# A change to a kernel

A Trainium2 kernel in Tile. Each change is traced through the code before it is run; then its result is given, and at the end why.

## The inputs

From the reference program:

~~~python
D_MODEL = 1024
BATCH = 1
SEQ = 256
DEPTH = 1
GRID_W = 64
CTX_LEN = 256
HEAD_DIM = 64
EPS = 1e-6
A_WIDTH = D_MODEL // 4
A_HEADS = A_WIDTH // HEAD_DIM
A_CHUNK = 128
B_WIDTH = D_MODEL // 2
B_HEADS = B_WIDTH // HEAD_DIM
B_KV_HEADS = 2
B_GROUP = B_HEADS // B_KV_HEADS
B_KV_WIDTH = B_KV_HEADS * HEAD_DIM
Q_BLOCK = 128
ROPE_AXIS_DIM = HEAD_DIM // 2
ROPE_BASE = 10000.0
C_WIDTH = D_MODEL // 4
C_HEADS = C_WIDTH // HEAD_DIM
C_CHUNK = 64
MIX_WIDTH = A_WIDTH + B_WIDTH + C_WIDTH
OFF_B = 2 * A_WIDTH
OFF_KV = OFF_B + B_WIDTH
OFF_C = OFF_KV + 2 * B_KV_WIDTH
OFF_G = OFF_C + 4 * C_WIDTH
IN_WIDTH = OFF_G + C_WIDTH
N_GROUPS = 4
EXPERTS_PER_GROUP = 8
N_EXPERTS = N_GROUPS * EXPERTS_PER_GROUP
TOP_K = 2
D_FF_EXPERT = D_MODEL // 2
MOE_BLOCK = 128
DEPTH_2 = 2
N_MIXERS = 2
N_MLA_LAYERS = (DEPTH_2 + N_MIXERS - 1) // N_MIXERS
N_HYENA_LAYERS = DEPTH_2 // N_MIXERS
MLA_HEADS = 8
Q_LORA = 256
KV_LORA = 128
QK_NOPE = 128
QK_ROPE = 64
QK_HEAD = QK_NOPE + QK_ROPE
def setup_inputs(seed=0):
    out = dict(first_inputs(seed))
    for name, value in second_inputs(seed + 1).items():
        if name != "x":
            out[name + "_2"] = value
    return out
def setup_inputs(seed=0):
    import zlib
    import numpy as np
    out = dict(_drawn_inputs(seed))
    spreads = {}
    factors = {'ctx': 2.843,
     'norm1_w': 5.013,
     'b_s': 6.331,
     'q_norm_w': 8.0,
     'k_norm_w': 8.0,
     'hgrn_norm_w': 8.0,
     'norm2_w': 3.578,
     'b_grp': 8.0,
     'b_exp': 7.807,
     'norm_mix_g_2': 3.288,
     'norm_ffn_g_2': 3.407,
     'mla_q_a_g_2': 8.0,
     'mla_kv_a_g_2': 8.0,
     'mla_q_norm_g_2': 8.0,
     'mla_k_norm_g_2': 8.0,
     'hy_b_in_2': 4.047,
     'hy_conv_b_2': 3.316,
     'hy_f_freq1_2': 8.0,
     'hy_f_freq2_2': 8.0,
     'hy_f_freq3_2': 7.081,
     'moe_bg_2': 8.0,
     'moe_be_2': 8.0}
    for name, (base, spread) in spreads.items():
        noise = np.random.default_rng([zlib.crc32(name.encode()), seed]).standard_normal(out[name].shape)
        drawn = base * np.exp(spread * noise) if base else spread * noise
        out[name] = __import__('jax').numpy.asarray(drawn.astype(out[name].dtype))
    for name, factor in factors.items():
        out[name] = (out[name] * factor).astype(out[name].dtype)
    return out
~~~

## The kernel

This version passes the check below. Parts that the changes do not touch are left out, as marked.

~~~python
from contextlib import ExitStack
import math
import numpy as np
import concourse.bass as bass
from concourse import mybir
from concourse.bass import ds
F32 = mybir.dt.float32
# ... lines 8 to 13 stand in the diff
PSUM = bass.MemoryType.PSUM
ENG = mybir.EngineType
D = 1024
# ... lines 17 to 23 stand in the diff
    def __init__(self, tc, es):
        self.tc, self.nc = tc, tc.nc
        self.n = 0
        self.last = [None] * 3
        self.const = es.enter_context(self.pool("const"))
        self.ps = {}
    def t(self, pool, shape, dt=F32, tag=None, **kw):
        self.n += 1
        tag = tag or f"t{self.n}"
        return pool.tile(shape, dt, tag=tag, name=f"{tag}_{self.n}", **kw)
    def pool(self, name, bufs=1, **kw):
        return self.tc.tile_pool(name=name, bufs=bufs, reuse_waits="tile", **kw)
    def later(self):
        es = ExitStack()
        for i in self.last:
            es.enter_context(self.tc.issue_after(i.ins))
# ... lines 40 to 44 left out
    def held(self):
        self.ahead -= 1
        return self.tc.issue_after(self.newt.ins) if self.newt and self.ahead < 0 else ExitStack()
# ... lines 48 to 50 left out
    def bank(self, name="bank"):
        return self.t(self.ps[name], [P, 512], F32, tag=name)
# ... lines 53 to 56 left out
def make_consts(k):
    nc, c = k.nc, k.const
    jp = k.t(c, [P, P], I32, "jp")
    nc.gpsimd.iota(jp, pattern=[[1, P]], base=0, channel_multiplier=-1)
    k.ident = k.t(c, [P, P], F32, "ident")
    nc.vector.tensor_scalar(k.ident, jp, 0.0, None, op0=ALU.is_equal)
    k.before = k.t(c, [P, P], BF16, "before")
    nc.vector.tensor_scalar(k.before, jp, 0.0, None, op0=ALU.is_gt)
    k.ones_bf = k.t(c, [P, P], BF16, "ones_bf")
    nc.vector.memset(k.ones_bf, 1.0)
    k.io64 = k.t(c, [P, CAP], F32, "io64")
# ... lines 68 to 73 stand in the diff
    (eng_copy or k.nc.scalar.copy)(h, src)
    k.nc.vector.tensor_tensor(l, src, h.bitcast(F32), op=ALU.subtract)
def first_max(k, pool, x, w, down, name):
    nc = k.nc
    n = x.shape[1]
    t = lambda w, tag: k.t(pool, [P, n, w], F32, name + tag)
    m, e, f = t(1, "m"), t(w, "e"), t(1, "f")
    nc.vector.tensor_reduce(m[:, :, 0], x, axis=AX.X, op=ALU.max)
    nc.vector.tensor_tensor(e, x, m.to_broadcast([P, n, w]), op=ALU.is_equal)
    nc.vector.tensor_tensor(e, e, down[:, None, :].to_broadcast([P, n, w]), op=ALU.mult)
    nc.vector.tensor_reduce(f[:, :, 0], e, axis=AX.X, op=ALU.max)
    nc.vector.tensor_tensor(e, e, f.to_broadcast([P, n, w]), op=ALU.is_equal)
    return m, e
class Route:
    def __init__(self, k, pool, NE, EPG, name):
        self.k, self.nc, self.pool, self.NE, self.EPG, self.name = k, k.nc, pool, NE, EPG, name
    def t(self, shape, tag, dt=F32):
        return self.k.t(self.pool, [P] + shape, dt, self.name + tag)
    def choose(self, pl, r, crow):
        k, nc, NE, EPG = self.k, self.nc, self.NE, self.EPG
        NL = NE + EPG
# ... lines 95 to 98 left out
        rows = lg.rearrange("p t g e -> p (t g) e")
        down = k.down[:, 8 - EPG:]
        split = lambda a: a.rearrange("p (t g) e -> p t g e", t=2)
        m1, oh1 = first_max(k, self.pool, rows, EPG, down, self.name + "a")
        l2 = self.t([10, EPG], "l2")
        nc.vector.scalar_tensor_tensor(l2, oh1, -3.0e38, rows, op0=ALU.mult, op1=ALU.add)
# ... lines 105 to 107 left out
        self.v, self.ohs = [m[:, :, 1:, 0] for m in (m1, m2)], [o[:, :, 1:] for o in (oh1, oh2)]
        self.gb = self.goh[:, :, :, None].to_broadcast([P, 2, 4, EPG])
        A, Ab = self.t([2, 4, EPG], "A"), self.t([2, NE], "Ab", BF16)
        nc.vector.tensor_tensor(A, self.ohs[0], self.ohs[1], op=ALU.add)
        nc.vector.tensor_tensor(Ab.rearrange("p t (g e) -> p t g e", g=4), A, self.gb, op=ALU.mult)
        pp = k.bank()
        pos = self.pos = pp[:, :3 * NE].rearrange("p (a e) -> p a e", a=3)
# ... lines 115 to 119 left out
        self.posm = self.t([2, NE], "posm")
        self.done = nc.vector.scalar_tensor_tensor(self.posm, pos[:, :2], 1.0, Ab, op0=ALU.add, op1=ALU.mult)
    def gates(self):
        k, nc, NE, EPG = self.k, self.nc, self.NE, self.EPG
        gx, gs = self.t([2, 4], "gx"), self.t([2, 1], "gs")
        nc.vector.tensor_tensor(gx, self.gl, self.gm.to_broadcast([P, 2, 4]), op=ALU.subtract)
        nc.scalar.activation(gx, gx, AF.Exp)
        nc.vector.tensor_reduce(gs[:, :, 0], gx, axis=AX.X, op=ALU.add)
        d8, d2 = self.t([2, 4], "d8"), self.t([2, 1], "d2")
        nc.vector.tensor_tensor(d8, self.v[1], self.v[0], op=ALU.subtract)
        nc.vector.tensor_tensor(d8, d8, self.goh, op=ALU.mult)
        nc.vector.tensor_reduce(d2[:, :, 0], d8, axis=AX.X, op=ALU.add)
        nc.scalar.activation(d2, d2, AF.Exp)
        den, g1, g2 = self.t([2, 1], "den"), self.t([2, 1], "g1"), self.t([2, 1], "g2")
        nc.vector.scalar_tensor_tensor(den, d2, 1.0, gs, op0=ALU.add, op1=ALU.mult)
# ... lines 135 to 149 stand in the diff
            nc.vector.tensor_scalar(self.flags[:, j], self.pos[:, 2], float(CAP * (j + 1)), None, op0=ALU.is_gt)
        nf = self.t([1], "nf")
        nc.vector.tensor_reduce(nf, self.flags, axis=AX.XY, op=ALU.add)
        self.ni = self.t([1], "ni", I32)
        nc.vector.tensor_copy(self.ni, nf)
    def count(self):
        k, nc, NE = self.k, self.nc, self.NE
        self.key = self.t([3 * NE], "key")
        nc.vector.tensor_scalar(self.key, k.io96[:, :3 * NE], -1.0, float(3 * NE), op0=ALU.mult, op1=ALU.add)
        self.nblk = nc.values_load(self.ni[0:1, 0:1], min_val=0, max_val=7)
def onehot(k, pool, r, g, tag):
    oh = k.t(pool, [P, 2, GE, CAP], F32R, tag)
    for t in range(2):
        k.chosen = k.nc.vector.tensor_tensor(
            oh[:, t], r.posm[:, t, g * GE:(g + 1) * GE, None].to_broadcast([P, GE, CAP]),
# ... lines 165 to 172 stand in the diff
        self.sb = es.enter_context(k.pool(name + "sb", 2))
        self.acc = [[k.acc() for h in range(2)] for t in range(2)]
        self.first = True
        self.xg, self.oh, self.st = {}, {}, {}
    def onehot(self, g, oh=None):
        self.oh[g] = oh or onehot(self.k, self.sb, self.r, g, "oh")
        self.xg[g] = {}
    def gather(self, g, c, oh=None, n=None):
# ... lines 181 to 204 stand in the diff
        g, i = divmod(e, GE)
        return self.xg[g][c][:, i * CAP:(i + 1) * CAP]
    def up_unit(self, e, u, w, x_of=None):
        s = self.state(e)
        if u == 0:
            s["p"] = self.k.bank()
        for j in range(2):
            c = 2 * u + j
            x = x_of(c) if x_of else self.x_of(e, c)
            for a in range(2):
                self.nc.tensor.matmul(s["p"][a * CAP:(a + 1) * CAP, :self.FF], x, w(a, c), start=(c == 0), stop=(c == 7))
    def evac(self, e):
        s = self.state(e)
        s["s"] = self.k.t(self.sb, [P, self.FF], F32, "s")
        self.nc.scalar.activation(s["s"], s["p"][:, :self.FF], AF.Copy)
    def turn(self, e):
        s, k = self.state(e), self.k
        pm = k.bank()
        for c in range(self.FF // P):
            self.nc.tensor.transpose(pm[:, c * P:(c + 1) * P], s["s"][:, c * P:(c + 1) * P], k.ident)
        s["t"] = pm[:, :self.FF].rearrange("p (c a s) -> p c a s", a=2, s=CAP)
    def silu(self, e):
        s = self.state(e)
        s["sg"] = self.k.t(self.sb, [P, self.FF // P, CAP], F32, "sg")
        self.nc.scalar.activation(s["sg"], s["t"][:, :, 0], AF.Silu)
# ... lines 230 to 241 stand in the diff
            nc.tensor.matmul(pm[:, t * W:(t + 1) * W], self.oh[g][:, t, i:i + 2].rearrange("p e s -> p (e s)"),
                             self.r.idg[:, t, :], start=True, stop=True)
        s["slots"] = pm
# ... lines 245 to 259 stand in the diff
            q["d", h] = self.k.bank()
        for i in range(2):
            self.nc.tensor.matmul(q["d", h][i * CAP:(i + 1) * CAP], self.state(2 * p + i)["av"][:, c], w[:, i],
                                  start=(c == 0), stop=(c == nk - 1))
# ... lines 264 to 276 stand in the diff
        s = self.pair(p)
        r = s["rows"]
        for t in range(2):
            for a in range(2):
                self.nc.tensor.matmul(self.acc[t][h], s["sc"][r, t], s["o", h][a][r],
                                      start=(a == 0 and self.first_of[h]), stop=(a == 1), skip_group_check=True)
        self.first_of[h] = False
    first_of = None
    def overflow(self, add):
        k, nc, r, NE = self.k, self.nc, self.r, self.NE
        wide, nck = self.FF == 512, self.FF // P
        r.count()
        with k.tc.If(r.nblk > 0):
            with k.tc.For_i(0, r.nblk, 1):
                T1 = lambda shape, tag, dt=F32: k.t(self.sb, shape, dt, "v" + tag, bufs=1)
                fl = r.flags.rearrange("p j e -> p (j e)")
                key, m = T1([P, 3 * NE], "key"), T1([P, 1], "m")
                nc.vector.tensor_tensor(key, fl, r.key, op=ALU.mult)
                nc.vector.tensor_reduce(m, key, axis=AX.X, op=ALU.max)
                sel = T1([P, 3, NE], "sel")
                nc.vector.tensor_scalar(sel.rearrange("p j e -> p (j e)"), key, m, None, op0=ALU.is_equal)
                nc.vector.tensor_tensor(fl, fl, sel.rearrange("p j e -> p (j e)"), op=ALU.subtract)
                ohe, sj, base = T1([P, NE], "ohe"), T1([P, 3], "sj"), T1([P, 1], "base")
                nc.vector.tensor_reduce(ohe, sel.rearrange("p j e -> p e j"), axis=AX.X, op=ALU.add)
                nc.vector.tensor_reduce(sj, sel, axis=AX.X, op=ALU.add)
                sj2, sj3 = T1([P, 3], "sj2"), T1([P, NE], "sj3")
                nc.vector.tensor_scalar(sj2, k.io96[:, 1:4], float(CAP), None, op0=ALU.mult)
                nc.vector.tensor_tensor(sj2, sj2, sj, op=ALU.mult)
                nc.vector.tensor_reduce(base, sj2, axis=AX.X, op=ALU.add)
                ef, ei = T1([P, 1], "ef"), T1([P, 1], "ei", I32)
                nc.vector.tensor_tensor(sj3, ohe, k.io96[:, :NE], op=ALU.mult)
                nc.vector.tensor_reduce(ef, sj3, axis=AX.X, op=ALU.add)
                nc.vector.tensor_copy(ei, ef)
                ereg = nc.values_load(ei[0:1, 0:1], engines=[ENG.SP], min_val=0, max_val=NE - 1)
                pe, p1 = T1([P, 2, NE], "pe"), T1([P, 2], "p1")
                nc.vector.tensor_tensor(pe, r.posm, ohe[:, None, :].to_broadcast([P, 2, NE]), op=ALU.mult)
                nc.vector.tensor_reduce(p1, pe, axis=AX.X, op=ALU.add)
                nc.vector.tensor_scalar(p1, p1, base, None, op0=ALU.subtract)
                oh = k.t(self.sb, [P, 2, 1, CAP], F32R, "oh")
                for t in range(2):
                    nc.vector.tensor_scalar(oh[:, t, 0], k.io64, p1[:, t:t + 1], None, op0=ALU.is_equal)
                e, g = "v", "v"
                self.xg[g] = {}
                self.st.pop(e, None)
                s = self.state(e)
                for c in range(8):
                    self.gather(g, c, oh, 1)
                    self.gathered(g, c, 1)
                x_of = lambda c: self.xg[g][c]
                def units(kind, u):
                    w = k.t(self.vpool, [P, 2, 512], F32, "vw", bufs=2)
# ... lines 328 to 332 left out
                        w = lambda a, c: w2[a][:, c % 2]
                    else:
                        w1 = units("g", u)
                        w = lambda a, c: w1[:, c % 2, a * 256:(a + 1) * 256]
                    self.up_unit(e, u, w, x_of)
                self.evac(e)
# ... lines 339 to 356 stand in the diff
                    out = q["d", h] = k.bank()
                    for u in range(nck // 2):
                        w = units("d", 2 * h + u if wide else h)
                        for i in range(2):
                            nc.tensor.matmul(out[r64], s["av"][:, 2 * u + i], w[:, i], start=(u == i == 0),
                                             stop=(2 * u + 2 == nck and i == 1))
# ... lines 363 to 367 left out
    def start(self, oh):
        self.onehot(0, oh)
# ... lines 370 to 372 left out
    def run(self):
        k, NE = self.k, self.NE
        self.first_of = [True, True]
        wide = self.FF == 512
        nck = self.FF // P
        seq = []
        for i in range(NE + 2):
            if i < NE:
                seq += [("g", i, u) for u in range(4)]
            for h in ([i % 2] if wide else [0, 1][:2 - i % 2 * 2]) if i >= 2 else []:
                seq += [("d", (i - 2) // 2, h * nck + u) for u in range(nck)]
        at = {}
        where = {x: n for n, x in enumerate(seq)}
        def add(n, f, *a):
            at.setdefault(n, []).append((f, a))
        for e in range(NE):
            n = where["g", e, 3]
            last = e == NE - 1
            add(n, self.evac, e)
            m = n + (0 if last else 2)
# ... lines 393 to 399 stand in the diff
                    d = where["d", e // 2, h * nck + nck - 1]
# ... lines 401 to 410 stand in the diff
            if kind == "d":
                self.down_unit(e, *divmod(u, nck), nck, self.load(kind, e, u))
            else:
                self.up_unit(e, u, self.load(kind, e, u))
            for f, a in at.pop(n, []):
# ... lines 416 to 423 left out
def offsets(spec):
    at, o = 0, {}
    for n, w in spec:
        o[n] = slice(at, at + w)
# ... lines 428 to 431 left out
def packed(g, invf):
# ... lines 433 to 444 left out
    rows = [g["q_norm_w"], g["k_norm_w"], g["hgrn_norm_w"], g["mla_q_norm_g_2"][:, P:], g["mla_k_norm_g_2"][:, P:],
            g["b_grp"], np.full((1, 4), -3.0e38, f32), g["b_exp"]]
    for l in range(2):
        rows += [g["moe_bg_2"][l:l + 1], g["moe_be_2"][l:l + 1]]
    r["v_rows"] = np.concatenate(rows + [invf], 1)
    routers = np.concatenate([g["w_grp"][0], np.zeros((D, 4), f32), g["w_exp"][0]] + [g[n][l] for l in range(2) for n in ("moe_wg_2", "moe_we_2")], 1)
# ... lines 451 to 476 left out
def host_consts():
# ... lines 478 to 482 left out
    ang = np.stack([row[:, None] * inv, col[:, None] * inv], axis=1).astype(f32)
# ... lines 484 to 491 left out
        same = (u // m) == (s // m)
# ... lines 493 to 502 left out
class Stream:
    def __init__(self, k, es, name, slots, size=2048, side="right", homes=None, once=()):
        self.k, self.name, self.size = k, name, size
        self.dma = k.nc.sync.dma_start
        self.homes = homes or [es.enter_context(k.pool(name, slots, side=side))]
        self.once, self.depth = list(once), slots
        self.items, self.idx, self.views = [], {}, {}
        self.next = 0
# ... lines 511 to 516 left out
    def add(self, key, fn):
        self.idx[key] = len(self.items)
        self.items.append((key, fn))
# ... lines 520 to 524 left out
    def get(self, key):
        self.upto(self.idx[key] + self.depth)
# ... lines 527 to 537 left out
    def pairs(self, *key):
        got, m = {}, self.size // 1024
        def pair(u):
            h, i = divmod(u, m)
            if h not in got:
                got[h] = self.get(key + (h,))
            return got[h][:, 2 * i:2 * i + 2]
        return pair
# ... lines 546 to 553 left out
def newton(k, pool, ssq, n, w, name):
# ... lines 555 to 561 left out
        at = 0
# ... lines 563 to 570 left out
    if w == 2:
# ... lines 572 to 576 left out
        for n, f in enumerate((1.0, 1.0, last)):
# ... lines 578 to 587 left out
def rms_rows(k, pool, x, name):
# ... lines 589 to 593 left out
    return newton(k, pool, (ssq[:, 0], ssq[:, 1]), D, 2, name)
def turned(k, pool, x, scale, shift, name, n=8, bank="bank"):
    hT = [k.t(pool, [P, n, T], F32R, name + a) for a in "hl"]
    for c in range(n):
        turn(k, pool, hT, x, c, None if scale is None else scale[:, c:c + 1], None if shift is None else shift[:, c:c + 1], bank)
    return hT
def turn(k, pool, hT, x, c, scale=None, shift=None, bank="bank"):
# ... lines 601 to 605 left out
    if shift is not None:
        v = k.t(pool, [P, T], F32, "hTv", bufs=2)
        nc.scalar.activation(v, pt[:, :T], AF.Identity, scale=scale, bias=shift)
        nc.vector.tensor_copy(h, v)
        k.turned = nc.vector.tensor_tensor(l, v, h.bitcast(F32), op=ALU.subtract)
    elif scale is not None:
        nc.scalar.activation(h, pt[:, :T], AF.Copy, scale=scale)
        k.turned = nc.vector.scalar_tensor_tensor(l, pt[:, :T], scale, h.bitcast(F32), op0=ALU.mult, op1=ALU.subtract)
    else:
        nc.scalar.activation(h, pt[:, :T], AF.Copy)
        k.turned = nc.vector.tensor_tensor(l, pt[:, :T], h.bitcast(F32), op=ALU.subtract)
def parts_of(k, pool, w):
# ... lines 618 to 620 left out
    k.last[0] = k.nc.scalar.activation(wh[:, :, :n], w, AF.Copy)
    with k.held():
        k.last[1] = k.nc.vector.tensor_tensor(wl[:, :, :n], w, wh[:, :, :n].bitcast(F32), op=ALU.subtract)
    return wh, wl
def dense(k, pool, jobs, w, KT=8, units=None):
    for u in range(KT // 2) if units is None else units:
        wh, wl = parts_of(k, pool, w(u))
        for out, xT, t, c0, n in jobs:
            for j in range(2):
                kt = 2 * u + j
                xh, xl = xT[0][:, kt, t * P:(t + 1) * P], xT[1][:, kt, t * P:(t + 1) * P]
                for a, (x, y) in enumerate(((xh, wh), (xl, wh), (xh, wl))):
# ... lines 633 to 641 left out
def rows_out(k, pool, cols, name):
    nc, n = k.nc, cols.shape[1]
    d = k.tc.dram_tile([n, P], F32, name=name)
# ... lines 645 to 650 left out
def row_in(k, pool, d, i, name):
    o = k.t(pool, [P, D], F32, name)
    k.nc.gpsimd.dma_start(o, d[i:i + 1].broadcast_to([P, D]))
    return o
def moe_prep(k, pool, l, g, ada, wr, br):
# ... lines 656 to 660 left out
    for c in range(8):
        nc.tensor.matmul(pt[:, :NL], ada[:, 24 + c:25 + c].to_broadcast([P, P]), wr[:, c], start=(c == 0), stop=(c == 7))
    crow = k.t(k.const, [P, NL], F32, f"crow{l}")
    nc.vector.tensor_tensor(crow, pt[:, :NL], br, op=ALU.add)
    return dict(s=cols[:, 8:16], crow=crow, rows=rows_out(k, pool, cols, f"mrows{l}"), wr=wr)
def cond_pads(k, cs):
# ... lines 667 to 672 left out
    nc.vector.tensor_reduce(k.pick, k.ident.rearrange("p (j a) -> p a j", a=32)[:, 0:2], axis=AX.X, op=ALU.add)
# ... lines 674 to 705 left out
class Block1:
    def __init__(self, k, I, xres):
        self.k, self.nc, self.I, self.x = k, k.nc, I, xres
        self.out = {}
    def first_loads(self, S):
        nc, I = self.nc, self.I
# ... lines 712 to 718 left out
        k, nc, I = self.k, self.nc, self.I
# ... lines 720 to 742 left out
    def hidden(self):
        k, nc = self.k, self.nc
        n1 = k.col("norm1_w")
        s1, sc = k.t(self.pa, [P, 8], F32, "s1"), k.t(self.pa, [P, 8], F32, "sc")
# ... lines 747 to 772 left out
    def mlp(self, z):
# ... lines 774 to 782 left out
        nc.vector.tensor_reduce(ss.rearrange("p (t h) -> p t h", t=2), sq.rearrange("p t (h d) -> p t h d", h=4),
                                axis=AX.X, op=ALU.add)
# ... lines 785 to 788 left out
        pm = k.bank()
# ... lines 790 to 852 left out
    def attn_head(self, t, h):
        k, nc = self.k, self.nc
        b, kv = 64 * (h % 2), h // 4
        sc = k.bank("sc")
        nc.tensor.matmul(sc, self.qT[b:b + 64, h // 2, t * P:(t + 1) * P], self.kT[b:b + 64, kv], start=True, stop=True)
        m = k.t(self.pm, [P, 1], F32, "am", bufs=3)
        nc.vector.tensor_reduce(m, sc, axis=AX.X, op=ALU.max, negate=True)
        nc.vector.tensor_scalar(m, m, 0.125, None, op0=ALU.mult)
        e, s = k.t(self.pm, [P, 512], F32, "ae", bufs=3), k.t(self.pm, [P, 1], F32, "as", bufs=3)
        nc.scalar.activation(e, sc, AF.Exp, bias=m, scale=0.125, accum_out=s)
# ... lines 863 to 940 left out
        for X, off in ((XS, 0), (XT, 896)):
# ... lines 942 to 977 left out
    def rec_scores(self, c, v):
# ... lines 979 to 983 left out
        for t in range(2):
            st = k.t(self.pm, [P, 2, P], F32, f"st{t}", bufs=1)
            for levels in ((0, 1, 2, 3), (4, 5, 6, 8)):
# ... lines 987 to 992 left out
                for i, l in enumerate(levels):
                    for h in range(2):
                        pv = pgs[h][:, i * P:(i + 1) * P]
# ... lines 996 to 1027 left out
        nc.vector.tensor_reduce(ss, sq, axis=AX.X, op=ALU.add)
# ... lines 1029 to 1038 left out
        nc.gpsimd.iota(a, pattern=[[1, P]], base=0, channel_multiplier=0)
        nc.gpsimd.iota(b, pattern=[[0, P]], base=0, channel_multiplier=1)
# ... lines 1041 to 1058 left out
def host_consts2():
# ... lines 1060 to 1063 left out
    sg = (-1.0) ** f
# ... lines 1065 to 1084 left out
class Block2:
    def __init__(self, k, I, x):
        self.k, self.nc, self.I, self.x = k, k.nc, I, x
        self.out = [None, None]
    def loads(self, tmp):
        k, nc, I = self.k, self.nc, self.I
# ... lines 1091 to 1158 left out
    def rotate(self, pool, out, x, n, t, which):
        k, nc = self.k, self.nc
        xg = k.t(pool, [P, 8, 64], F32, "rg")[:, :n]
# ... lines 1162 to 1215 left out
    def mla_keys(self, pool, pw, pq, w):
# ... lines 1217 to 1219 left out
        for u in range(2):
            wh, wl = parts_of(k, pw, w[:, 2 * u:2 * u + 2])
            for j in range(2):
                for t in range(2):
# ... lines 1224 to 1227 left out
                    av = acc.rearrange("p (h a d) -> p h a d", h=2, a=2)
# ... lines 1229 to 1241 left out
    def mla_attend(self, pool, i):
        k, nc = self.k, self.nc
        scale = 192.0 ** -0.5
# ... lines 1245 to 1247 left out
        for t in range(2):
            sc = k.bank("sc")
# ... lines 1250 to 1273 left out
        oh, ol = (a[:, 2 * i:2 * i + 2].rearrange("p h t -> p (h t)") for a in self.oT)
        nc.scalar.activation(oh, acc, AF.Copy)
        nc.vector.tensor_tensor(ol, acc, oh.bitcast(F32), op=ALU.subtract)
# ... lines 1277 to 1282 left out
    def project_out(self, pool):
        for h in range(2):
            residual(self.k, pool, self.x, self.out[h], self.g1, h)
    def filter_first(self, pool):
        k, nc, I = self.k, self.nc, self.I
# ... lines 1288 to 1298 left out
        for l in range(3):
# ... lines 1300 to 1302 left out
            nc.scalar.activation(a, pt[:64, :T], AF.Identity, scale=fv[:, 2 * l + 1:2 * l + 2], bias=fb[:, l:l + 1])
# ... lines 1304 to 1306 left out
    def filter_spectrum(self, pool, o, c, scratch):
# ... lines 1308 to 1316 left out
        nc.vector.tensor_tensor(hd, pt.rearrange("p (d t) -> p d t", d=2), dec[:, None, :].to_broadcast([P, 2, T]), op=ALU.mult)
        s, d = (k.t(pool, [P, T], F32, "f" + n) for n in "sd")
        ss, r = (k.t(pool, [P, 2], F32, "f" + n) for n in ("ss", "rr"))
        for i, junk in enumerate((s, d)):
# ... lines 1321 to 1327 left out
        nc.vector.scalar_tensor_tensor(d, hd[:, 0], r[:, 0:1], hd[:, 1], op0=ALU.mult, op1=ALU.subtract)
        yield
        pt = k.fbank()
        for n, src in enumerate((s, d)):
# ... lines 1332 to 1352 left out
    def hyena_proj(self, pool, pw, w, j, out):
        k, nc = self.k, self.nc
        acc = [k.acc() for _ in range(4)]
        for u in range(4):
            wh, wl = parts_of(k, pw, w(u))
            for i in range(4):
                for jj in range(2):
                    kt = 2 * u + jj
                    for a, (x, y) in enumerate(((0, wh), (1, wh), (0, wl))):
                        nc.tensor.matmul(acc[i][:, :T], y[:, jj, i * P:(i + 1) * P], self.hT[x][:, kt],
                                         start=(kt == 0 and a == 0), stop=(kt == 7 and a == 2))
        for i in range(4):
# ... lines 1365 to 1370 left out
            nc.scalar.activation(a, up[:, 1:T + 1], AF.Identity, scale=self.cw[:, 1, c:c + 1], bias=self.cb[:, c:c + 1])
# ... lines 1372 to 1374 left out
    def long_conv(self, pool, K, zT, gate, out):
        k, nc = self.k, self.nc
        z = k.t(pool, [P, 2, 512], F32, "z", bufs=1)
        for n, op in enumerate((ALU.add, ALU.subtract)):
# ... lines 1379 to 1384 left out
        Y = k.t(pool, [P, 2, 2, 512], F32, "Y", bufs=1)
        for f in range(2):
# ... lines 1387 to 1392 left out
            Yf = [Y[:, f, n].rearrange("p (c d) -> p c d", c=4) for n in range(2)]
# ... lines 1394 to 1398 left out
            nc.vector.tensor_tensor(Yf[1], Yf[1], b, op=ALU.subtract)
        for i in range(0, 4, 2):
            pt = k.bank()
            for ii in range(2):
                for n in range(2):
                    for f in range(2):
                        nc.tensor.matmul(pt[:, (2 * n + ii) * P:(2 * n + ii + 1) * P], Y[:, f, n, (i + ii) * P:(i + ii + 1) * P],
                                         self.unfold[:, f, n], start=(f == 0), stop=(f == 1))
            c = slice(i, i + 2)
# ... lines 1408 to 1412 left out
            nc.vector.tensor_tensor(y[:, :, P:][:, :, ::-1], e, o, op=ALU.subtract)
# ... lines 1414 to 1418 left out
def ffn_in(k, tmp, rp, x, M):
    nc = k.nc
    r = rms_rows(k, rp, x, "rx")
# ... lines 1422 to 1424 left out
    for c in range(8):
# ... lines 1426 to 1432 left out
        else:
            nc.scalar.activation(xT[:, c], pt, AF.Copy, scale=M["s"][:, c:c + 1])
# ... lines 1435 to 1438 left out
def ffn_rows(k, tmp, x, r, srow, shrow, h2h):
    nc = k.nc
    hs = []
    for t in range(2):
        h = k.t(tmp, [P, D], F32, "h2", bufs=2)
# ... lines 1444 to 1446 left out
        nc.scalar.activation(h2h[:, t], h, AF.Copy)
# ... lines 1448 to 1465 left out
class Phase:
    def __init__(self, k, es):
        self.k, self.es = k, es
    def __call__(self, name, bufs=1, es=None, side="left"):
        return (es or self.es).enter_context(self.k.pool(name, bufs, side=side))
# ... lines 1471 to 1511 left out
def moe_phase(k, I, x, l, M, after=None, store=None):
    nc, tc = k.nc, k.tc
    NE, FF = (32, 512) if l is None else (16, 256)
    pre = "m1" if l is None else f"n{l}"
    with ExitStack() as es:
        ph = Phase(k, es)
        k.psum(es, fill=1, acc=4, bank=3)
        hp = ph(pre + "h")
# ... lines 1520 to 1522 left out
        else:
            S = Stream(k, es, "ring", RINGS[pre], 4096)
# ... lines 1525 to 1527 left out
        def load(kind, e, u):
# ... lines 1529 to 1535 left out
        def fetch(w, kind, e, u):
# ... lines 1537 to 1539 left out
            elif l is None:
                src = I["w13"][ds(e, 1), u // 2][:, :, "gu".index(kind), u % 2 * 2:u % 2 * 2 + 2]
            elif kind == "d":
                src = I["moe_w_down_2"][l, ds(e, 1), u]
            else:
                src = I["moe_w_in"][l, ds(e, 1)][:, :, 2 * u:2 * u + 2]
            nc.sync.dma_start(w, src.rearrange("a p c f -> p (a c) f"))
        h2h, h2l = k.t(hp, [P, 2, D], F32R, "h2h"), k.t(hp, [P, 2, D], F32R, "h2l")
        with ExitStack() as e1:
            if l is None:
# ... lines 1550 to 1555 stand in the diff
            hs = ffn_rows(k, tmp, x, r, srow, shrow, h2h)
            R.choose(pl, r, M["crow"])
            oh = onehot(k, hp, R, 0, "oh0")
            with tc.issue_after(k.chosen.ins):
                last = k.rowed
                for t in range(2):
                    i = (nc.gpsimd if t in LOP else nc.vector).tensor_tensor(h2l[:, t], hs[t], h2h[:, t].bitcast(F32), op=ALU.subtract)
                    if t in LOP:
                        last = i
# ... lines 1565 to 1571 stand in the diff
            with tc.issue_after(m.gathers.ins):
                R.gates()
            with (tc.manual_schedule() if str(l) in MAN else ExitStack()):
                m.run()
            if after:
                with tc.issue_after(m.ready.ins), tc.issue_after(last.ins), ExitStack() as e2:
                    after(ph("pl", 2, es=e2))
# ... lines 1579 to 1584 stand in the diff
                    if store:
                        store(h)
            add()
            m.overflow(add)
            k.newt = None
def block1(k, I, x, b2, prep):
    b = Block1(k, I, x)
    nc = k.nc
    with ExitStack() as es:
        ph = Phase(k, es)
        ep = es.enter_context(ExitStack())
        k.psum(ep, bank=4, acc=4)
# ... lines 1597 to 1625 left out
        k.psum(ep, bank=3, acc=4, fill=1)
        fill = [(None, j) for j in range(4, 12)] + [(0, j) for j in range(NA0)]
        def filler(pe):
# ... lines 1629 to 1634 left out
            elif j >= 9:
# ... lines 1636 to 1647 left out
        b.pm = ph("pm", es=eg)
# ... lines 1649 to 1667 left out
        def p4():
            out, oc = wi(4)
            V["v"], V["vc"] = b.keep(out, "v", 0, 256, nc.scalar.copy), b.keep(oc, "vc", 0, 256, nc.scalar.copy)
            b.sg = b.keep(out, "sg", 256, 256, act(AF.Silu))
        def p1():
            b.attn_q(b.pm, wi(1)[0])
# ... lines 1674 to 1681 left out
        steps = {"r": lambda: rec.pop(0)(), "0": p0, "1": p1, "2": p2, "3": p3, "4": p4, "h": hw,
                 "c": lambda: b.ctx_state(V["clf"], V["ckk"], V["vc"]), "k": lambda: b.attn_keys(b.pm, *V["kv"]),
# ... lines 1684 to 1689 left out
        k.psum(ep, bank=2, po=1, ao=1, sc=2, pt=1, fill=1)
        b.pm = ph("pa2")
# ... lines 1692 to 1696 left out
        def parts(n):
            if n == 0:
                b.yT = [k.t(b.phc, [P, 8, T], F32R, "hcT" + a) for a in "hl"]
                b.g1 = row_in(k, b.pm, b.g1d, 0, "g1row")
# ... lines 1701 to 1710 left out
        for n in PLAN:
            if n == "|":
                ep.close()
                k.psum(ep, pt=2, sc=2, out=2, ao=2)
# ... lines 1715 to 1720 left out
        for h in range(2):
            residual(k, b.pm, b.x, b.out[h], b.g1, h)
    k.last_fill = SB.last
    return b
def mla(k, I, x, b2, prep):
    nc, tc = k.nc, k.tc
    with ExitStack() as es:
        ph = Phase(k, es)
        ep = es.enter_context(ExitStack())
        k.psum(ep, bank=3, acc=4, fill=1)
# ... lines 1731 to 1752 left out
        def filler(pe):
# ... lines 1754 to 1757 left out
            elif l == 0 and j >= 9:
# ... lines 1759 to 1767 left out
        with ExitStack() as e2:
            pm, pw = ph("pm", es=e2), ph("pw", 2, es=e2)
            b2.mla_latent(pm, pm, pw, SA.pairs("wd", 0))
# ... lines 1771 to 1773 left out
        with ExitStack() as e2:
            pm, pw = ph("pm", es=e2), ph("pw", 2, es=e2)
            b2.mla_queries(pm, pw, pq, [lambda j=j: SA.get(("uq", j)) for j in range(3)])
            assert fillers() == "k"
            b2.mla_keys(pm, pw, pq, SA.get("ukv"))
# ... lines 1779 to 1783 left out
        k.psum(ep, bank=2, sc=2, pv=1, out=2, fill=1)
# ... lines 1785 to 1790 left out
        b2.project(pw, wo[1], b2.oT, 1, range(4), "sc")
        b2.g1 = row_in(k, pp, b2.g1d, 0, "g1row")
# ... lines 1793 to 1795 left out
def hyena(k, I, x, b2, prep):
    nc = k.nc
    with ExitStack() as es:
# ... lines 1799 to 1813 left out
        def filler(pe):
            j = fill.pop(0)
            b2.ada(1, j, pf, SB, pe)
            if j == 5:
                b2.g1 = row_in(k, pg, rows_out(k, pf, k.ada[1][:, 16:24], "g1b"), 0, "g1row")
            elif j >= 9:
# ... lines 1820 to 1834 left out
        X = {}
        def proj(j):
            o, h = divmod(j, 2)
            X[o, h] = k.t(px, [P, 4, T], F32, f"x{o}", bufs=2)
            b2.hyena_proj(pi, pw, SA.pairs("hi", j), j, X[o, h])
        def conv(o, h):
            z, gate = (X[2, h], X[0, h]) if o == 0 else (X[0, h], X[1, h])
            b2.long_conv(pz, K[o, h], z, gate, gate)
            spectra(4)
        def out(u):
            if u == 0:
                b2.out = [[k.acc() for _ in range(2)] for _ in range(2)]
            y = [k.t(pz, [P, 4, T], F32R, "z"), k.t(pz, [P, 4, T], F32R, "Y")]
            hilo(k, y[0], y[1], X[1, u], lambda o, i: nc.scalar.activation(o, i, AF.Copy))
            for h in range(2):
                w = SA.get(("ho", h, u))
                for c in range(0, 4, 2):
                    wp = parts_of(k, pw, w[:, c:c + 2])
                    for t in range(2):
                        for i in range(2):
                            for a, (x, v) in enumerate(((0, 0), (1, 0), (0, 1))):
# ... lines 1856 to 1887 left out
def body(tc, I, out):
    nc = tc.nc
    with ExitStack() as es:
# ... lines 1891 to 1899 left out
        def rows(m, name, pool, ada, j, *args):
# ... lines 1901 to 1922 left out
        moe_phase(k, I, x, 1, M[1], store=store)
# ... lines 1924 to 1928 left out
    arrays, I = {}, {}
# ... lines 1930 to 1932 left out
        I[name] = nc.dram_tensor(f"in_{name}_dram", a.shape, mybir.dt.from_np(a.dtype), kind="ExternalInput").ap()
# ... lines 1934 to 1938 left out
~~~

## The check

Each version is built for the chip and then run in the instruction-level simulator with its race detector on. The run must end, and the outputs must be finite and agree with the reference within bounds. A version can fail by a data race, a semaphore race, a deadlock, NaN or inf, wrong values, a read of memory that it has not written, or a refusal by the build. The simulator fills memory that was never written with NaN and refuses most reads of bytes that still belong to an earlier tile. Tile gives a tile its slot at its first write; tiles of one tag take their slots in the order in which the code first writes them, while other ready work may be reordered; a deadlock over slots is found when the kernel is built.

## Change 1, to the kernel above

~~~diff
--- before.py
+++ after.py
@@ -8,6 +8,7 @@
 F32R = mybir.dt.float32r
 BF16 = mybir.dt.bfloat16
 I32 = mybir.dt.int32
+U32 = mybir.dt.uint32
 AF = mybir.ActivationFunctionType
 ALU = mybir.AluOpType
 AX = mybir.AxisListType
@@ -17,7 +18,7 @@
 T = 256
 P = 128
 CAP = 64
-GE = 4
+GE = 8
 BIG = 1.0e30
 XG = 8
 class Ctx:
@@ -68,6 +69,8 @@
     nc.gpsimd.iota(k.io64, pattern=[[1, CAP]], base=1, channel_multiplier=0, allow_small_or_imprecise_dtypes=True)
     k.io96 = k.t(c, [P, 96], F32, "io96")
     nc.gpsimd.iota(k.io96, pattern=[[1, 96]], base=0, channel_multiplier=0, allow_small_or_imprecise_dtypes=True)
+    k.place = k.t(c, [P, 2, 2], F32, "place")
+    nc.gpsimd.iota(k.place, pattern=[[T, 2], [P, 2]], base=1, channel_multiplier=1, allow_small_or_imprecise_dtypes=True)
     k.down = k.t(c, [P, 8], F32, "down")
     nc.vector.tensor_scalar(k.down, k.io96[:, :8], -1.0, 8.0, op0=ALU.mult, op1=ALU.add)
 def hilo(k, h, l, src, eng_copy=None):
@@ -135,15 +138,19 @@
         nc.vector.reciprocal(g1, den)
         nc.vector.tensor_tensor(g2, g1, d2, op=ALU.mult)
         G, G2 = self.t([2, NE], "G"), self.t([2, NE], "G2")
-        for o, oh, g in ((G, self.ohs[0], g1), (G2, self.ohs[1], g2)):
+        H, H2 = self.t([2, NE], "H"), self.t([2, NE], "H2")
+        for n, (o, q, oh, g) in enumerate(((G, H, self.ohs[0], g1), (G2, H2, self.ohs[1], g2))):
             nc.vector.tensor_tensor(o.rearrange("p t (g e) -> p t g e", e=EPG), oh, self.gb, op=ALU.mult)
+            nc.vector.tensor_tensor(q, o, k.place[:, n, :, None].to_broadcast([P, 2, NE]), op=ALU.mult)
             nc.vector.tensor_tensor(o, o, g.to_broadcast([P, 2, NE]), op=ALU.mult)
         nc.vector.tensor_tensor(G, G, G2, op=ALU.add)
-        idg = self.t([2, P + 2 * NE], "idg", F32R)
+        idg = self.t([2, P + 4 * NE], "idg", F32R)
         nc.vector.tensor_copy(idg[:, :, :P], k.ident[:, None, :].to_broadcast([P, 2, P]))
-        gv = idg[:, :, P:].rearrange("p t (e a) -> p t e a", a=2)
-        nc.vector.tensor_copy(gv[:, :, :, 0], G)
-        nc.vector.tensor_tensor(gv[:, :, :, 1], G, gv[:, :, :, 0].bitcast(F32), op=ALU.subtract)
+        self.info = gv = idg[:, :, P:].rearrange("p t (e a) -> p t e a", a=4)
+        nc.vector.tensor_tensor(gv[:, :, :, 0], H, H2, op=ALU.add)
+        nc.vector.tensor_copy(gv[:, :, :, 1], G)
+        nc.vector.tensor_tensor(gv[:, :, :, 2], G, gv[:, :, :, 1].bitcast(F32), op=ALU.subtract)
+        nc.vector.tensor_tensor(gv[:, :, :, 3], H, H, op=ALU.subtract)
         self.idg = idg
         self.flags = self.t([3, NE], "flags")
         for j in range(3):
@@ -165,8 +172,9 @@
             k.io64[:, None, :].to_broadcast([P, GE, CAP]), op=ALU.is_equal)
     return oh
 class Moe:
-    def __init__(self, k, es, name, r, h2h, h2l, load, NE, FF):
+    def __init__(self, k, es, name, r, h2h, h2l, load, NE, FF, Y):
         self.k, self.nc, self.r = k, k.nc, r
+        self.Y, self.ND = Y, NE // 2 - (1 if FF == 512 else 2)
         self.h2h, self.h2l = h2h, h2l
         self.load = load
         self.NE, self.FF, self.name = NE, FF, name
@@ -181,24 +189,17 @@
         k, nc = self.k, self.nc
         n = n or GE
         oh = self.oh[g] if oh is None else oh
-        N = n * CAP
-        o = c % 2 * 256
-        if o == 0:
-            self.gp = k.bank()
+        self.gp = k.bank()[:, :n * CAP]
         for a, h in enumerate((self.h2h, self.h2l)):
             for t in range(2):
-                i = nc.tensor.matmul(self.gp[:, o:o + N], h[:, t, c * P:(c + 1) * P],
+                i = nc.tensor.matmul(self.gp, h[:, t, c * P:(c + 1) * P],
                                      oh[:, t], start=(a == t == 0), stop=(a == t == 1))
         return i
     def gathered(self, g, c, n=None):
         k, nc = self.k, self.nc
         n = n or GE
-        if c % 2 == 0:
-            return
-        xg = k.t(self.sb, [P, 2, n * CAP], F32, "xg", bufs=XG)
-        self.gathers = nc.scalar.activation(xg, self.gp.rearrange("p (a s) -> p a s", a=2)[:, :, :n * CAP], AF.Copy)
-        for j in range(2):
-            self.xg[g][c - 1 + j] = xg[:, j]
+        xg = self.xg[g][c] = k.t(self.sb, [P, n * CAP], F32, "xg", bufs=XG)
+        self.gathers = nc.scalar.activation(xg, self.gp, AF.Copy)
     def state(self, e):
         return self.st.setdefault(e, {})
     def x_of(self, e, c):
@@ -230,12 +231,12 @@
     def act(self, e):
         s = self.state(e)
         s["av"] = self.k.t(self.sb, [P, self.FF // P, CAP], F32, "a", bufs=3)
-        self.nc.vector.tensor_tensor(s["av"], s["t"][:, :, 1], s["sg"], op=ALU.mult)
+        self.acted = self.nc.vector.tensor_tensor(s["av"], s["t"][:, :, 1], s["sg"], op=ALU.mult)
     def pair(self, p):
         return self.st.setdefault(("pair", p), {})
     def slots(self, p):
         k, nc, s = self.k, self.nc, self.pair(p)
-        W = P + 2 * self.NE
+        W = P + 4 * self.NE
         pm = k.bank()
         g, i = divmod(2 * p, GE)
         for t in range(2):
@@ -245,15 +246,42 @@
     def slots_out(self, p):
         k, nc, s = self.k, self.nc, self.pair(p)
         pm = s["slots"]
-        W = P + 2 * self.NE
-        sc = k.t(self.sb, [P, 2, P], F32R, "sc")
+        W = P + 4 * self.NE
+        sc = k.t(self.sb, [P, 2, P], F32R, "sc", bufs=self.NE // 2 - self.ND)
         pv = pm[:, :2 * W].rearrange("p (t w) -> p t w", t=2)
         nc.scalar.activation(sc, pv[:, :, :P], AF.Copy)
         gt = k.t(self.sb, [P, 1], F32, "gt")
         for i in range(2):
-            rows, c = slice(i * CAP, (i + 1) * CAP), P + 4 * p + 2 * i
+            rows, c = slice(i * CAP, (i + 1) * CAP), P + 4 * (2 * p + i) + 1
             nc.vector.tensor_reduce(gt[rows], pv[rows, :, c:c + 2], axis=AX.XY, op=ALU.add)
         s["sc"], s["gt"], s["rows"] = sc, gt, slice(0, P)
+    def places(self, g):
+        k, nc = self.k, self.nc
+        n = GE // 2
+        pm = k.bank()
+        for j in range(n):
+            e = g * GE + 2 * j
+            for t in range(2):
+                nc.tensor.matmul(pm[:, 8 * j:8 * j + 8], self.oh[g][:, t, 2 * j:2 * j + 2].rearrange("p e s -> p (e s)"),
+                                 self.r.info[:, t, e:e + 2].rearrange("p e a -> p (e a)"), start=(t == 0), stop=(t == 1))
+        pv = pm[:, :8 * n].rearrange("p (j i a) -> p i j a", i=2, a=4)
+        gt, idx, z = k.t(self.sb, [P, n], F32, "gts"), k.t(self.sb, [P, n], U32, "idx"), k.t(self.sb, [P, n], F32, "free", bufs=1)
+        for i in range(2):
+            r = slice(i * CAP, (i + 1) * CAP)
+            nc.vector.tensor_reduce(gt[r], pv[r, i, :, 1:3], axis=AX.X, op=ALU.add)
+            nc.vector.tensor_scalar(z[r], pv[r, i, :, 0], 0.0, 4096.0, op0=ALU.is_equal, op1=ALU.mult)
+            nc.vector.scalar_tensor_tensor(idx[r], pv[r, i, :, 0], -1.0, z[r], op0=ALU.add, op1=ALU.add)
+        for j in range(n):
+            s = self.pair(g * n + j)
+            s["gt"], s["idx"] = gt[:, j:j + 1], idx[:, j:j + 1]
+    def out_rows(self, p, h):
+        k, nc, s = self.k, self.nc, self.pair(p)
+        if h == 0:
+            s["y"] = k.t(self.sb, [P, D], F32, "y")
+        nc.scalar.activation(s["y"][:, h * 512:(h + 1) * 512], s["d", h], AF.Copy, scale=s["gt"])
+        if h:
+            self.sent = nc.gpsimd.indirect_dma_start(self.Y, bass.IndirectOffsetOnAxis(ap=s["idx"], axis=0), s["y"], None,
+                                                     bounds_check=2 * T - 1, oob_is_err=False)
     def down_unit(self, p, h, c, nk, w):
         q = self.pair(p)
         if c == 0:
@@ -264,13 +292,14 @@
     def out_hi(self, p, h):
         s, k, nc = self.pair(p), self.k, self.nc
         r = s["rows"]
-        oh = k.t(self.sb, [P, 512], F32R, "o_h")
+        s["ot"] = k.t(self.sb, [P, D], F32R, "y")
+        oh = s["ot"][:, :512]
         nc.scalar.activation(oh[r], s["d", h][r], AF.Copy, scale=s["gt"][r])
         s["oh", h] = oh
     def out_lo(self, p, h):
         s, k, nc = self.pair(p), self.k, self.nc
         oh, r = s["oh", h], s["rows"]
-        ol = k.t(self.sb, [P, 512], F32R, "o_l")
+        ol = s["ot"][:, 512:]
         nc.vector.scalar_tensor_tensor(ol[r], s["d", h][r], s["gt"][r], oh[r].bitcast(F32), op0=ALU.mult, op1=ALU.subtract)
         s["o", h] = (oh, ol)
     def scatter(self, p, h):
@@ -339,18 +368,18 @@
                 self.turn(e)
                 self.silu(e)
                 self.act(e)
-                W = P + 2 * NE
+                W = P + 4 * NE
                 q = self.pair(e)
                 r64 = q["rows"] = slice(0, CAP)
                 pm = k.bank()
                 for t in range(2):
                     nc.tensor.matmul(pm[r64, t * W:(t + 1) * W], oh[:, t, 0], r.idg[:, t, :], start=True, stop=True)
                 pv = pm[r64, :2 * W].rearrange("p (t w) -> p t w", t=2)
-                q["sc"] = k.t(self.sb, [P, 2, P], F32R, "sc")
+                q["sc"] = k.t(self.sb, [P, 2, P], F32R, "sc", bufs=self.NE // 2 - self.ND)
                 nc.scalar.activation(q["sc"][r64], pv[:, :, :P], AF.Copy)
                 gx, q["gt"] = T1([CAP, 2, NE, 2], "gx"), k.t(self.sb, [P, 1], F32, "gt")
                 for t in range(2):
-                    nc.vector.tensor_tensor(gx[:, t], pv[:, t, P:].rearrange("p (e a) -> p e a", a=2),
+                    nc.vector.tensor_tensor(gx[:, t], pv[:, t, P:].rearrange("p (e a) -> p e a", a=4)[:, :, 1:3],
                                             ohe[r64, :, None].to_broadcast([CAP, NE, 2]), op=ALU.mult)
                 nc.vector.tensor_reduce(q["gt"][r64], gx.rearrange("p t e a -> p (t e a)"), axis=AX.X, op=ALU.add)
                 for h in range(2):
@@ -393,7 +422,10 @@
             add(m, self.turn, e)
             add(m, self.silu, e)
             add(m, self.act, e)
-            if e % 2 == 0:
+            if e % 2 == 0 and e // 2 < self.ND:
+                for h in range(2):
+                    add(where["d", e // 2, h * nck + nck - 1], self.out_rows, e // 2, h)
+            elif e % 2 == 0:
                 add(n - 1, self.slots, e // 2)
                 add(n, self.slots_out, e // 2)
                 for h in range(2):
@@ -401,10 +433,12 @@
                     add(d, self.out_hi, e // 2, h)
                     add(d, self.out_lo, e // 2, h)
                     add(d + 2, self.scatter, e // 2, h)
+        for g in range(NE // GE):
+            add(where["g", g * GE + 1, 1], self.places, g)
         for g in range(1, NE // GE):
             add(where["g", g * GE - 3, 0], self.onehot, g)
-            for c in range(8):
-                n = where["g", g * GE - 2 + c // 4, c % 4]
+            for c, u in enumerate((1, 1, 2, 2, 3, 4, 4, 5)):
+                n = where["g", g * GE - 1, 0] + u
                 add(n, self.gather, g, c)
                 add(n, self.gathered, g, c)
         for n, (kind, e, u) in enumerate(seq):
@@ -1550,6 +1584,11 @@
                 k.t(ph("pad", es=e1), [P, PAD * 256], F32, "pad")
             rp = ph(pre + "r", es=e1, side="left" if l is None else "right")
             tmp = ph(pre + "t", es=e1)
+            Y = tc.dram_tile([2 * T, D], F32, name=pre + "Y")
+            zero = k.t(rp, [P, D], F32, "zero")
+            nc.gpsimd.memset(zero, 0.0)
+            for c in range(2 * T // P):
+                nc.gpsimd.dma_start(Y[c * P:(c + 1) * P], zero)
             shrow, srow = (row_in(k, rp, M["rows"], i, n) for i, n in enumerate(("shrow", "srow")))
             pl, r = ffn_in(k, tmp, rp if l is None else tmp, x, M)
             R = Route(k, hp, NE, NE // 4, pre)
@@ -1565,7 +1604,7 @@
                     else:
                         low = i
         with ExitStack() as e1:
-            m = Moe(k, e1, pre, R, h2h, h2l, load, NE, FF)
+            m = Moe(k, e1, pre, R, h2h, h2l, load, NE, FF, Y)
             m.fetch = fetch
             m.low = low
             m.start(oh)
@@ -1579,6 +1618,14 @@
             op = m.vpool = ph(pre + "o", es=e1)
             with tc.issue_after(last.ins):
                 g2 = row_in(k, op, M["g2"], 0, "g2row")
+            for h, t in ((0, 0), (0, 1), (1, 0), (1, 1)):
+                y, c = k.t(op, [P, 2, 512], F32, "vw", bufs=2), slice(h * 512, (h + 1) * 512)
+                with tc.issue_after(m.sent.ins):
+                    nc.gpsimd.dma_start(y, Y.rearrange("(c t p) d -> t p c d", c=2, p=P)[t][:, :, c])
+                with tc.issue_after(m.acted.ins):
+                    nc.vector.tensor_tensor(y[:, 0], y[:, 0], y[:, 1], op=ALU.add)
+                    nc.vector.tensor_tensor(y[:, 0], y[:, 0], g2[:, c], op=ALU.mult)
+                    nc.vector.tensor_tensor(x[:, t, c], x[:, t, c], y[:, 0], op=ALU.add)
             def add():
                 for h in range(2):
                     residual(k, op, x, [m.acc[t][h] for t in range(2)], g2, h)
~~~

### Trace

1. The diff in order.
 - `U32` is added and `GE` goes from 4 to 8.
 - `k.place` [P,2,2] is added.
 - `gates` adds tags H and H2, makes idg P+4*NE wide, and adds the `info` view.
 - `Moe` takes `Y` and sets `ND`.
 - `gather`/`gathered` use one bank and one xg tile per c.
 - `acted` is kept.
 - slots/slots_out use the new W and the new sc bufs.
 - New `places` adds tags gts, idx, free. New `out_rows` adds tag y and an indirect DMA.
 - out_hi/out_lo share tag y.
 - Overflow gets the new W and columns 1:3.
 - `run` gets a new timetable.
 - `Y` (DRAM, [512,1024]) is zeroed and then read back through tag vw.

2. Row numbers. `place` with `pattern=[[T, 2], [P, 2]], base=1, channel_multiplier=1` gives 256n+128t+p+1, so 1..512. H is that number times the one-hot of choice n. Are H and H2 ever both nonzero for one expert? `l2` pushes the first choice down by 3e38, so the two choices differ and H+H2 is a single number. The index range 0..511 covers each (choice, token) once, so no row repeats inside one scatter.

3. Info columns: 0 number, 1 gate high, 2 gate low, 3 `H - H` = 0. All four are written before `places` reads them, so nothing is unwritten. Integers up to 512 survive F32R rounding. Width: NE=32 gives W=256 and 2W=512, exactly a bank. NE=16 gives W=192, 384 in all.

4. slots_out: c = P+4(2p+i)+1, taking c:c+2, is columns 1 and 2 of expert 2p+i. Overflow takes `[:, :, 1:3]` into gx [CAP,2,NE,2]. Both match.

5. gather: `k.bank()[:, :n * CAP]` has 512 columns, one full bank, N=512. Each group runs a=t=0 start to a=t=1 stop. With n=1 it has 64 columns and `x_of` returns xg[g][c], [P,64]. Shapes agree.

6. xg slots: XG=8 and a group now needs 8, so c of group g takes the slot of c in group g-1. Is that slot's last reader always earlier in code? Let s = where["g",7,0]; unit u reads c=2u,2u+1.
 - c=0,1 are gathered at s+1, after units 0 and 1.
 - c=2,3 at s+2, after unit 1.
 - c=4 at s+3, after unit 2.
 - c=5,6 at s+4 and c=7 at s+5, after unit 3.
 Are they early enough for expert 8? Wide: i=7 has four d units, so g(8,0) is s+8. Narrow: odd i has none, so g(8,0)=s+4 reads c=0,1, s+5 reads 2,3, s+6 reads 4,5 and s+7 reads 6,7. Each was gathered strictly earlier. The same holds at 15 and 23.

7. Banks, bufs 3. Wide i=7: P7 is live with short gather banks, and evac(7) stands before gather 4 at s+3. At s+5 D, the turn bank and gather 7 are live, three. Narrow s+5 has P8, turn(7), gather 7: three. At g(1,1): P1, turn(0), places(0): three. Would strict rotation block G2 behind P7? In the old order P2 was followed by a gather bank, a slots bank and a second gather bank before evac(2), a fourth allocation while P2 was live. That needs slots taken from whichever is free, which fits the described free pool. No cycle follows.

8. `places` matmuls: column group 8j, start at t=0, stop at t=1, then the next j. The Trainium skill's PSUM page says a start clears the whole bank's bits but not data. Group j is complete by then, so later clearing costs nothing. Output rows 64i.. of pair j hold expert 2j+i, and `"p (j i a) -> p i j a"` picks that diagonal block.

9. Vector operands in `places`: the reduce gives [64,4]; tensor_scalar reads PSUM only; scalar_tensor_tensor has one PSUM and one SBUF tensor. A free slot has number 0, z=4096, idx=4095. A used slot has idx=number-1. Both partition halves of gt, z and idx are written, and U32 never sees a negative value.

10. Indirect DMA: gpsimd issues it, SBUF y to DRAM Y, `bounds_check=2 * T - 1, oob_is_err=False`, so 4095 is dropped. The y tile gets columns 0..511 at h=0 and 512..1023 at h=1; D banks are written on all 128 partitions by both i. First use: pair 0's out_rows is at d(0,3), i=2, after places(0) at g(1,1). Last pair 14 is in group 3, whose places run at e=25.

11. gts/idx live ranges: group g-1's last out_rows is at i=8g+1 in the wide case, after places(g). Two groups live, bufs 2. Group g-2 is finished by then. oh: group 0 is in hp, and onehot(3) at e=21 reuses group 1's slot, last read by places(1) at e=9 and its gathers before e=8. Closed.

12. Tail pairs: ND=15 (wide) leaves pair 15; ND=6 leaves 6 and 7. `first_of` starts True, so the first scatter into acc carries start, now at pair 15 or 6. sc bufs 1 and 2 equal the number of such pairs. Tag y: for pair 6, scatter(6,0) at d+2 is registered before out_hi(6,1) at the same position, so two slots suffice. slots_out overwrites the gt from `places` later, with an equal value.

13. Y ordering. Zero DMAs, scatters and reads are all Tile accesses on Y, so completion waits come from its tracking. The skill's DMA page says one queue does not order dependent DMAs; those tracked waits do. A row for an overflowed token stays zero, and overflow adds that token through acc, so it counts once.

14. Read-back: `"(c t p) d -> t p c d"` matches 256c+128t+p. Four vw tiles in two slots: the third DMA waits for the first tile's vector ops, which sit after `acted`. Does `acted` of expert 31 need anything behind that DMA? Pair 15 uses no gpsimd in printed lines; no cycle. x gains (y0+y1)*g2, then acc*g2.

15. Space: oh +2048*2, oh0 +2048, idg +512, H/H2 +512 (wide), sc -1024, zero +4096; y 8192 replaces o_h/o_l 8192. Around 10 KiB, though zero lives in the earlier, closed `e1`. The ring sizes and PAD are in left-out lines, so the total cannot be formed.

16. Weighing: no printed line gives a fault. The riskiest new access is the scatter into Y with its index; it is closed by the `4096.0` term with `bounds_check` and by Y being zeroed first. Remaining doubt is SBUF space and how the builder takes a strided [P,1] index on a DRAM tile. The forecast is a pass.

Verdict before the run: it passes the check (chance of passing: 76 in 100).

### Result

The version passed the check.

## Why change 1 passed

A near version deadlocked:

~~~text
DeadlockException: Deadlock detected!
Tile vw_1819_7962 (needed by I-7963, InstDMACopy from kernel.py::1622) is waiting for a slot of tag 'vw' of pool 'n0o' (bufs=2); all of that tag's slots are held by vw_1817_7952, vw_1818_7957.
Tile sc_1798_7860 (needed by I-7861, InstActivation from kernel.py::252) is waiting for a slot of tag 'sc' of pool 'n0sb' (bufs=1); all of that tag's slots are held by sc_1781_7781.
Tile bank_1805_7880 (needed by I-7881, InstMatmult from kernel.py::288) is waiting for a slot of tag 'bank' of pool 'psbank' (bufs=3); all of that tag's slots are held by bank_1796_7851, bank_1800_7865, bank_1802_7873.
[cut]
~~~

From that version to this one (the hunks that bear on the fault; one other is left out):

~~~diff
--- before.py
+++ after.py
@@ -248,5 +248,5 @@
         pm = s["slots"]
         W = P + 4 * self.NE
-        sc = k.t(self.sb, [P, 2, P], F32R, "sc", bufs=1)
+        sc = k.t(self.sb, [P, 2, P], F32R, "sc", bufs=self.NE // 2 - self.ND)
         pv = pm[:, :2 * W].rearrange("p (t w) -> p t w", t=2)
         nc.scalar.activation(sc, pv[:, :, :P], AF.Copy)
@@ -374,5 +376,5 @@
                     nc.tensor.matmul(pm[r64, t * W:(t + 1) * W], oh[:, t, 0], r.idg[:, t, :], start=True, stop=True)
                 pv = pm[r64, :2 * W].rearrange("p (t w) -> p t w", t=2)
-                q["sc"] = k.t(self.sb, [P, 2, P], F32R, "sc", bufs=1)
+                q["sc"] = k.t(self.sb, [P, 2, P], F32R, "sc", bufs=self.NE // 2 - self.ND)
                 nc.scalar.activation(q["sc"][r64], pv[:, :, :P], AF.Copy)
                 gx, q["gt"] = T1([CAP, 2, NE, 2], "gx"), k.t(self.sb, [P, 1], F32, "gt")
~~~

The tightest place is tag `sc` where `FF` is 256. There `ND` is 8-2=6, so pairs 6 and 7 both take `slots_out`. `add(n, self.slots_out, e // 2)` puts pair 7's at unit ("g",14,3). Pair 6's down units follow at i=14, and `add(d + 2, self.scatter, e // 2, h)` reads `s["sc"]` for pair 6 only after them. Two `sc` tiles are therefore live, and `bufs=self.NE // 2 - self.ND` gives 8-6=2. The wide phase has one such pair and gets 16-15=1.

The near version had `bufs=1`. Its message shows sc_1798_7860 of pool 'n0sb' waiting on the slot of sc_1781_7781, likely pairs 7 and 6. The ring likely closes on ScalarE: in the written order that `tc.manual_schedule()` keeps, pair 7's `sc` write at ("g",14,3) stands before pair 6's `out_hi` at ("d",6,1), and the scatters that free the old `sc` need what `out_hi` writes; pair 7's slots bank is held until `sc` is written, one of the three banks held while bank_1805_7880 waits, likely pair 6's down bank for h=1. The vw_1819_7962 wait is likely a consequence.

The build stopped there, so nothing reached a chip.

The trace in hindsight. The forecast was right. Step 12 decided it: "sc bufs 1 and 2 equal the number of such pairs". It did not set `slots_out` of pair 7 against the scatters of pair 6, and step 16 called the scatter into `Y` the riskiest access instead.

Step 7 is false in "P2 was followed by a gather bank, a slots bank and a second gather bank": turn(1) at ("g",2,1) takes one too, so four banks follow P2 before evac(2), and the last is the fifth allocation. Its inference about free slots still holds.

Step 15 left the space total open because ring sizes are not printed; the pass settles that it fits. The pass also settles that the build and simulator accept the strided [P,1] index. Neither settles the chip.

To carry over. When a change sets the slot count of a tag in a hand-ordered unit timetable, list each tile's first write and last read by unit for every size the code runs, and count how many are live before the oldest is released.
